# A change to a kernel

A Trainium2 kernel in raw Bass. Each change is traced through the code before it is run; then its result is given, and at the end why.

## The inputs

From the reference program:

~~~python
D_MODEL = 1024
BATCH = 1
SEQ = 256
DEPTH = 4
CHUNK = 64
QBLOCK = 128
ROPE_THETA = 10000.0
EPS = 1e-6
N_MIXERS = 3
N_A = (DEPTH + 2) // 3
N_B = (DEPTH + 1) // 3
N_C = DEPTH // 3
A_WIDTH = D_MODEL
CONV_WIDTH = 3
B_HEADS = 16
B_HEAD_DIM = 64
B_WIDTH = B_HEADS * B_HEAD_DIM
IDX_HEADS = 8
IDX_DIM = 64
IDX_ROPE_DIM = 32
TOPK_MAX = 256
B_IN_COLS = 4 * B_WIDTH + IDX_HEADS * IDX_DIM + IDX_DIM + IDX_HEADS
C_HEADS = 16
C_Q_LORA = 384
C_KV_LORA = 256
C_NOPE = 64
C_ROPE = 32
C_V = 64
C_QK = C_NOPE + C_ROPE
C_WIDTH = C_HEADS * C_V
C_IN_COLS = C_Q_LORA + C_KV_LORA + C_ROPE + C_WIDTH
DEPTH_2 = 2
N_MIXERS_2 = 2
EXPAND = 2
D_INNER = EXPAND * D_MODEL
POOL_WINDOWS = (2, 4, 8, 16)
N_POOL_GROUPS = len(POOL_WINDOWS)
POOL_GROUP_DIM = D_INNER // N_POOL_GROUPS
SB_HEADS = 16
SB_QK_DIM = 64
SB_V_DIM = D_INNER // SB_HEADS
SB_QK_WIDTH = SB_HEADS * SB_QK_DIM
Q_BLOCK = 128
RMS_EPS = 1e-6
N_POOL_LAYERS = (DEPTH_2 + 1) // 2
N_SB_LAYERS = DEPTH_2 // 2
def setup_inputs(seed=0):
    out = dict(first_inputs(seed))
    for name, value in second_inputs(seed + 1).items():
        if name != "x":
            out[name + "_2"] = value
    return out
def setup_inputs(seed=0):
    import zlib
    import numpy as np
    out = dict(_drawn_inputs(seed))
    spreads = {}
    factors = {'b_norm': 2.781,
     'b_q_norm': 8.0,
     'b_k_norm': 8.0,
     'c_norm': 8.0,
     'c_q_lat_norm': 8.0,
     'c_kv_lat_norm': 8.0,
     'c_q_norm': 8.0,
     'c_k_norm': 8.0,
     'norm_g_2': 4.042,
     'pool_scale_2': 7.192,
     'norm_f_2': 2.712}
    for name, (base, spread) in spreads.items():
        noise = np.random.default_rng([zlib.crc32(name.encode()), seed]).standard_normal(out[name].shape)
        drawn = base * np.exp(spread * noise) if base else spread * noise
        out[name] = __import__('jax').numpy.asarray(drawn.astype(out[name].dtype))
    for name, factor in factors.items():
        out[name] = (out[name] * factor).astype(out[name].dtype)
    return out
~~~

## The kernel

This version passes the check below. Parts that the changes do not touch are left out, as marked.

~~~python
from contextlib import ExitStack
import numpy as np
import concourse.bass as bass
from concourse import mybir
F32 = mybir.dt.float32
F32R = mybir.dt.float32r
I32 = mybir.dt.int32
ACT = mybir.ActivationFunctionType
ALU = mybir.AluOpType
ds = bass.ds
P = 128
D = 1024
T = 256
NK = D // P
NT = T // P
SLOT = 4096
EPS = 1e-6
NEG = -1.0e30
HIDDEN = -1.0e38
TAKEN = -3.0e38
TOPK = 64
HEADS = 16
W384 = 384
# ... lines 24 to 26 left out
A0, B0, C0, A1, P0, S0, END = 0, 10, 22, 32, 42, 58, 74
# ... lines 28 to 48 left out
        self.eng, self.sem, self.n, self.reg, self.per = eng, sem, 0, None, 0
# ... lines 50 to 59 left out
def build(nc, a, out):
    ctx = ExitStack()
    with ctx:
# ... lines 63 to 65 left out
        def put(name, shape, dt=F32):
# ... lines 67 to 70 left out
        raw = [put(f"raw{i}", [P, SLOT]) for i in range(2)]
        whi = [put(f"whi{i}", [P, SLOT], F32R) for i in range(2)]
        wlo = [put(f"wlo{i}", [P, SLOT], F32R) for i in range(2)]
        xT = put("xT", [P, NK, T])
        xh_at = base[0]
        xh, xl = put("xh", [P, NK, T], F32R), put("xl", [P, NK, T], F32R)
# ... lines 77 to 97 left out
        score = at("score", [P, W384], F32, arena_at + 37 * tile_bytes)
# ... lines 99 to 124 left out
        pick = put("pick", [P, W384])
        r = put("r", [P, T])
        r2 = put("r2", [P, T])
        rT = put("rT", [P, 8])
# ... lines 129 to 141 left out
        acc = ctx.enter_context(nc.psum_tensor("acc", [P, 4, 512], F32))
        aux = ctx.enter_context(nc.psum_tensor("aux", [P, 4, 512], F32))
        sems = {}
        def sem(name):
            if name not in sems:
                sems[name] = ctx.enter_context(nc.semaphore(name))
            return sems[name]
        landed = [sem("landed0"), sem("landed1")]
        hi_ready, lo_ready = sem("hi_ready"), sem("lo_ready")
        unit_done = sem("unit_done")
# ... lines 152 to 176 left out
        def q_signal(e):
            return (("q_psum", 1), ("q_psum", 2), ("q_psum", 3), ("unit_done", C0 + 5),
                    ("q_psum", 4), ("unit_done", C0 + 6), ("q_psum", 5), ("unit_done", C0 + 7))[e]
        def k_square(e):
            return arena[:, 44 + e % 4, :]
        def turn_bank(i):
            if i < 12:
                return (aux[:, 0, :], aux[:, 1, :], acc[:, 2, :], acc[:, 3, :])[i % 4]
            return (acc[:, 1, :], acc[:, 2, :], acc[:, 3, :], acc[:, 1, :])[i - 12]
        def turn_out(i):
            t = 16 + 2 * i if i < 8 else 2 * (i - 8)
            return arena[0:96, t:t + 2, :], (G_CK if i < 8 else G_CQ)
        def heads96(bank):
            return bank[0:96, :].rearrange("p (n t) -> p n t", n=2)
# ... lines 191 to 197 stand in the diff
            return (acc[:, t, 0:512], acc[:, 2 + t, 0:T], aux[:, 2 + t, 0:T])[piece]
        FINAL = (slice(0, 512), slice(512, 768), slice(768, 1024))
        def aux_tile(n):
            return aux[:, n // 2, (n % 2) * T:(n % 2) * T + T]
# ... lines 202 to 224 left out
        def free_slot(eng, u):
            eng.wait_ge(lo_ready, 2 * u - 2)
        @block.sync
        def _(sp):
            def load(u, pieces):
                if u >= 2:
                    free_slot(sp, u)
                for dst, src in pieces:
                    sp.dma_start(dst, src).then_inc(landed[u % 2], 16)
# ... lines 234 to 245 left out
            def conv_layer(u0, j):
# ... lines 247 to 255 left out
                def step(b, f, guard):
                    dst = slot(b, 8, 512)
                    if guard is not None:
                        sp.wait_ge(lo_ready, guard)
                    for s in range(4):
                        sp.dma_start(dst[:, :, s * P:s * P + P], src[s][:, :, ds(f * P, P)])\
                            .then_inc(landed[b], 16)
# ... lines 263 to 313 left out
            sp.wait_ge(unit_done, S0 + 12)
# ... lines 315 to 321 left out
        def _(act):
# ... lines 323 to 345 left out
            def first_quarter(u, q):
                c = slice(1024 * q, 1024 * q + 1024)
                act.wait_ge(sem(f"first_in{q}" if u == 0 else f"second_in{q}"), 32)
                A(whi[u][:, c], raw[u][:, c], ACT.Copy).then_inc(sem("first_hi") if q % 2 == 0 else hi_ready, 1)
            def split_half(b, lo, hi, third=False):
                A(whi[b][:, lo:hi], (raw_third if third else raw[b])[:, lo:hi], ACT.Copy).then_inc(hi_ready, 1)
            def split_quarter(u, q):
                if q == 0:
                    act.wait_ge(landed[u % 2], 64 * (u // 2))
                    act.wait_ge(unit_done, u - 1)
                c = half_cut(u)[1] // 4
                ins = A(whi[u % 2][:, c * q:c * q + c], raw[u % 2][:, c * q:c * q + c], ACT.Copy)
                if q % 2:
                    ins.then_inc(hi_ready, 1)
            def split(u, part=(0, 1)):
                cut, end = half_cut(u)
                if 0 in part:
                    act.wait_ge(landed[u % 2], 64 * (u // 2))
                    if u >= 2:
                        act.wait_ge(unit_done, u - 1)
                    split_half(u % 2, 0, cut)
                if 1 in part:
                    split_half(u % 2, cut, end)
# ... lines 369 to 380 left out
            def root(m, log=False):
                act.wait_ge(sem("ms_ready"), m + 1)
                if log:
                    me.link(A(rT[:, 2:4], rT[:, 0:2], ACT.Ln))
                    A(rT[:, 4:6], rT[:, 2:4], ACT.Exp, scale=-0.5).then_inc(sem("sd_ready"), 1)
                    return
                A(rT[:, 2:4], rT[:, 0:2], ACT.Sqrt).then_inc(sem("sd_ready"), 1)
            def y_high(count, dst, src):
                act.wait_ge(sem("y_ready"), count)
                A(dst, src, ACT.Copy).then_inc(sem("yh_ready"), 1)
            y_count = [0]
            def conv_layer(u0, m):
                cgS, zr, sz, yA = (arena[:, n, :] for n in (10, 12, 14, 17))
                def step(b, i, j, u):
                    act.wait_ge(unit_done, u + 1)
                    A(cgS, acc_tile(b, 1), ACT.Copy).then_inc(sem("cg_ready"), 1)
                    act.wait_ge(landed[b], i * 64 + 64 * (u0 // 2 + 1))
# ... lines 398 to 403 left out
                    A(yh[:, ds(j, 1), :], yA, ACT.Copy).then_inc(sem("yh_ready"), 1)
# ... lines 405 to 415 left out
                first_quarter(1, q)
            act.wait_ge(sem("angle_ready"), 2)
            for s in range(2):
                A(trig[:, s, :, :], work[:, 2 + s, 0:96].rearrange("p (t c) -> p t c", t=NT), ACT.Sin)\
# ... lines 420 to 429 stand in the diff
                    if j >= 4:
                        act.wait_ge(sem("turned"), j - 3)
                    A(raw_slot(j), acc[:, 2 * (TOKEN_UNITS[e] % 2) + j % 2, :], ACT.Copy, scale=rT[:, 4 + j % 2:5 + j % 2])\
                        .then_inc(sem("tok_raw"), 1)
            def token_squares(e):
                for j in (2 * e, 2 * e + 1):
                    act.wait_ge(sem("tok_raw"), j + 1)
                    if j >= 4:
                        act.wait_ge(sem("square_used"), j - 3)
                    A(square_slot(j), raw_slot(j), ACT.Square).then_inc(sem("tok_square"), 1)
            def token_out(e):
                for j in (2 * e, 2 * e + 1):
                    act.wait_ge(sem("turned"), j + 1)
                    t0, t = TOKEN_TILES[e], j % 2
                    A(arena[:, t0:t0 + 4, t * P:t * P + P], turned_bank(j).rearrange("p (n t) -> p n t", n=4), ACT.Copy)\
                        .then_inc(sem("tok_out"), 1)
            def half_root(g):
# ... lines 447 to 456 stand in the diff
            act.wait_ge(sem("ki_row"), 1)
            for t in range(NT):
                A(kis[:, t, 0:64], acc[:, 3, 72 * t:72 * t + 64], ACT.Copy, scale=rT[:, 4 + t:5 + t])
# ... lines 460 to 504 stand in the diff
            silu(24, 4, 1)
            def softmax_heads(layer):
                nc.scalar.preload_act_table_set("natural_log_exp_and_others")
                h0 = HEADS * layer
                y_count[0] += 8
# ... lines 510 to 517 stand in the diff
                        A(L[:, 0:P], L[:, 0:P], ACT.Exp, bias=st[:, 0:1], scale=nf[:, i:i + 1], accum_out=st[:, 2:3])\
                            .then_inc(sem("exp_ready"), 1)
                        A(L[:, P:W384], L[:, P:W384], ACT.Exp, bias=st[:, 1:2], scale=nf[:, HEADS + i:HEADS + i + 1],
                          accum_out=st[:, 3:4]).then_inc(sem("exp_ready"), 1)
                    if 2 <= i <= HEADS + 1:
# ... lines 523 to 526 left out
                        A(work[:, 2 + h % 2, :], aux[:, 2 + h % 2, 0:W384], ACT.Copy)\
                            .then_inc(sem("pt_ready"), 1)
                    if layer == 0 and i in SPARSE_SPLITS:
# ... lines 530 to 547 left out
            def turn_copy(i):
                act.wait_ge(sem("head_turned"), i + 1)
                dst, gain = turn_out(i)
                A(dst, heads96(turn_bank(i)), ACT.Copy, scale=G[0:96, gain:gain + 1]).then_inc(sem("turn_out_a"), 1)
# ... lines 552 to 564 left out
            act.wait_ge(unit_done, C0 + 2)
# ... lines 566 to 573 left out
            A(lat[:, 0, 0:336], acc[:, 2, 0:336], ACT.Copy, scale=lfac[:, 2:3]).then_inc(sem("lat_a"), 1)
# ... lines 575 to 583 left out
            for c in range(4):
# ... lines 585 to 588 left out
                A(kfull[2 * (c // 2)][:, h:h + 4, 0:64], src[:, :, 0:64], ACT.Copy).then_inc(sem("k_raw_a"), 1)
# ... lines 590 to 601 left out
            for c in range(4):
# ... lines 603 to 606 left out
                A(qraw[2 * g][:, h:h + 4, :], src, ACT.Copy).then_inc(sem("q_out_a"), 1)
# ... lines 608 to 636 left out
            for i, (kind, g) in enumerate(POOL_UNITS):
# ... lines 638 to 648 left out
                if (kind, g) in (("z", 0), ("mix", 0), ("mix", 1), ("mix", 2)):
                    n = g + (kind == "mix")
                    act.wait_ge(sem("pooled"), n + 1)
                    A(ph[:, :, :], pad[2][:, :, 16:16 + T], ACT.Copy).then_inc(sem("ph_ready"), 1)
# ... lines 653 to 700 left out
            act.wait_ge(sem("rt_ready"), 7)
# ... lines 702 to 708 left out
        def _(dve):
            me = Chain(dve, sem("dve_chain"))
            V = nc.vector
            TT, TS, STT = V.tensor_tensor, V.tensor_scalar, V.scalar_tensor_tensor
            def split_half(b, lo, hi, third=False):
                TT(wlo[b][:, lo:hi], (raw_third if third else raw[b])[:, lo:hi], whi[b][:, lo:hi].bitcast(F32),
                   ALU.subtract).then_inc(lo_ready, 1)
            def first_quarter(u, q):
# ... lines 717 to 719 left out
                else:
                    dve.wait_ge(hi_ready, 2 * u + q // 2 + 1)
                TT(wlo[u][:, c], raw[u][:, c], whi[u][:, c].bitcast(F32), ALU.subtract)\
                    .then_inc(sem("first_lo") if q % 2 == 0 else lo_ready, 1)
            def split_quarter(u, q):
                if q % 2 == 0:
                    dve.wait_ge(hi_ready, 2 * u + 1 + q // 2)
# ... lines 727 to 729 left out
                if q % 2:
                    ins.then_inc(lo_ready, 1)
            def split(u, part=(0, 1)):
                cut, end = half_cut(u)
                if 0 in part:
                    dve.wait_ge(hi_ready, 2 * u + 1)
                    split_half(u % 2, 0, cut)
                if 1 in part:
                    dve.wait_ge(hi_ready, 2 * u + 2)
                    split_half(u % 2, cut, end)
            def renorm(m, gain):
                for c in range(5):
                    if c < 4:
# ... lines 743 to 746 left out
                        elif m:
                            dve.wait_ge(unit_done, (A0, B0, C0, A1, P0, S0, END)[m])
# ... lines 749 to 753 left out
                        else:
                            TT(dst, src, dst, ALU.add).then_inc(sem("x_ready"), 1)
                    if c and gain is not None:
                        dve.wait_ge(sem("x_ready"), 4 * m + c)
                        for n in (2 * c - 2, 2 * c - 1):
                            dve.wait_ge(sem("xh_ready"), 8 * m + n + 1)
                            STT(xl[:, n, :], xT[:, n, :], G[:, gain + n:gain + n + 1], xh[:, n, :].bitcast(F32),
                                ALU.mult, ALU.subtract).then_inc(sem("xl_ready"), 1)
                    if m == 0 and c:
                        first_quarter(0, c - 1)
            def token_squares(m):
                dve.wait_ge(sem("sq_ready"), 2 * m + 2)
                me.link(TT(arena[:, 0:4, :], arena[:, 0:4, :], arena[:, 4:8, :], ALU.add))
                me.link(TT(arena[:, 0:2, :], arena[:, 0:2, :], arena[:, 2:4, :], ALU.add))
                TT(arena[:, 0, :], arena[:, 0, :], arena[:, 1, :], ALU.add).then_inc(sem("sq_sum"), 1)
            def newton(x, ms, t):
                me.link(TT(t, x, x, ALU.mult))
                me.link(STT(t, t, -0.5, ms, ALU.mult, ALU.mult))
                return STT(x, t, 1.5, x, ALU.add, ALU.mult)
            def factor(m, square=False, spread=True, log=False):
                dve.wait_ge(sem("ssq_done"), m + 1)
                TS(rT[:, 0:2], aux[:, 0, 0:2], 1.0 / D, EPS, ALU.mult, ALU.add).then_inc(sem("ms_ready"), 1)
                dve.wait_ge(sem("ms_ready"), m + 1)
                dve.wait_ge(sem("sd_ready"), m + 1)
                if not log:
                    me.link(V.reciprocal(rT[:, 4:6], rT[:, 2:4]))
                newton(rT[:, 4:6], rT[:, 0:2], rT[:, 6:8]).then_inc(sem("rt_ready"), 1)
                if spread:
                    spread_copy(m, square)
# ... lines 783 to 790 left out
            def take(u, t, name, scale=None, s=None, space=acc):
                dve.wait_ge(unit_done, u + 1)
# ... lines 793 to 806 left out
            V.tensor_copy(G[:, 16:G_COLS], aux[:, 2, 16:G_COLS]).then_inc(sem("g_ready"), 1)
            dve.wait_ge(sem("g_ready"), 1)
            factor(0, square=True)
            def conv_layer(u0, j2, k):
# ... lines 811 to 814 left out
                def step(b, j, u):
                    dve.wait_ge(unit_done, u + 1)
# ... lines 817 to 820 left out
                    dve.wait_ge(hi_ready, u * 2 + 5)
# ... lines 822 to 826 left out
                    me.link(STT(c1, upad[:, 0:T], col(w0, j), c1, ALU.mult, ALU.add))
                    dve.wait_ge(hi_ready, u * 2 + 6)
# ... lines 829 to 835 left out
                    for b in range(2):
                        step(b, i * 2 + b, i * 2 + (u0 + b))
                me.leave(3)
            conv_layer(A0, 0, 0)
# ... lines 840 to 847 stand in the diff
                    t, n = j % 2, 16 if e == 0 else 32
                    dve.wait_ge(sem("tok_raw"), j + 1)
                    if j >= 2:
                        dve.wait_ge(sem("tok_done"), j - 1)
                    raw, turn = by_head(raw_slot(j)), by_head(turn_slot(j))
                    sin = idx_tab[:, 1, t, :] if e == 0 else qk_tab[:, 1 - e % 2, 1, t, :]
                    TT(turn[:, :, 0:n], raw[:, :, n:2 * n], over_heads(sin[:, 0:n]), ALU.mult)
                    TT(turn[:, :, n:2 * n], raw[:, :, 0:n], over_heads(sin[:, n:2 * n]), ALU.mult)\
                        .then_inc(sem("tok_turn"), 1)
            def token_sums(e):
                for j in (2 * e, 2 * e + 1):
                    c = HEADS * (j % 2) + 8 * (e // 3)
                    dve.wait_ge(sem("tok_square"), j - 1)
                    V.tensor_reduce(hf[:, 0, 1 - e % 2, c:c + 8], by_head(square_slot(j)), mybir.AxisListType.X, ALU.add)\
                        .then_inc(sem("square_used"), 1)
            def half_mean(g):
                dve.wait_ge(sem("square_used"), 4 * g + 4)
                TS(half_heads(0, g), half_heads(0, g), 1 / 64, EPS, ALU.mult, ALU.add).then_inc(sem("hmB_ready"), 1)
            def half_factor(g):
                dve.wait_ge(sem("hrB_ready"), g + 1)
                me.link(newton(half_heads(1, g), half_heads(0, g), half_heads(2, g)))
                q = fqB.rearrange("p (t g h) -> p t g h", t=NT, g=2)[:, :, g, :]
                nq = nf[:, :].rearrange("p (t g h) -> p t g h", t=NT, g=2)[:, :, g, :]
                me.link(TS(q, q, 64 ** -0.5, None, ALU.mult))
                TS(nq, q, -1.0, None, ALU.mult).then_inc(sem("hfB_ready"), 1)
            split(B0 + 2, (1,))
            token_turn(0)
# ... lines 875 to 877 left out
            me.link(TS(wi[:, :, :], wi[:, :, :], float(8 ** -0.5 * 64 ** -0.5), None, ALU.mult))
            TT(ki_b[:, :, 0:16], kis[:, :, 16:32], idx_tab[:, 1, :, 0:16], ALU.mult)
            me.link(TT(ki_b[:, :, 16:32], kis[:, :, 0:16], idx_tab[:, 1, :, 16:32], ALU.mult))
            me.link(TT(kis[:, :, 0:32], kis[:, :, 0:32], idx_tab[:, 0, :, :], ALU.mult))
# ... lines 882 to 893 stand in the diff
                    if h == 0:
                        ins = TS(score[:, lo:hi], src[:, lo:hi], w, None, ALU.mult)
                    else:
                        ins = STT(score[:, lo:hi], src[:, lo:hi], w, score[:, lo:hi], ALU.mult, ALU.add)
                    if t == 0:
                        ins.then_inc(sem("idx_half"), 1)
                    else:
# ... lines 901 to 936 stand in the diff
                dve.wait_ge(sem("yl_ready"), gate_n[0])
                TT(ytmp[:, :], o, arena[:, z0 + t, :], ALU.mult).then_inc(sem("y_ready"), 1)
                gate_n[0] += 1
            gate_n = [8]
            def softmax_heads(layer, bias, z0):
                h0 = HEADS * layer
                for i in range(HEADS + 4):
                    if layer == 0 and i == 10:
                        take(B0 + 9, 28, "z_raw")
                    if layer == 1 and i == 10:
# ... lines 947 to 978 left out
            dve.wait_ge(lo_ready, 2 * (B0 + 11) + 2)
# ... lines 980 to 982 left out
            def turn_copy(i):
                dve.wait_ge(sem("head_turned"), i + 1)
                dst, gain = turn_out(i)
                TS(dst, heads96(turn_bank(i)), G[0:96, gain:gain + 1], None, ALU.mult).then_inc(sem("turn_out_v"), 1)
            def latent_low(n):
                gain = G_KVL + n - 3 if n >= 3 else G_QL + n
                STT(yl[:, n, :], aux_tile(n - 3) if n >= 3 else acc_tile(1, n), G[:, gain:gain + 1],
                    yh[:, n, :].bitcast(F32), ALU.mult, ALU.subtract).then_inc(sem("latl_ready"), 1)
            split(C0 + 2, (0,))
            factor(2, spread=False, log=True)
            dve.wait_ge(sem("rt_ready"), 3)
# ... lines 994 to 1001 left out
            TS(lms[:, :], lms[:, :], EPS, None, ALU.add).then_inc(sem("lat_ms"), 1)
# ... lines 1003 to 1012 left out
            TS(lat[:, 1, 0:336], acc[:, 3, 0:336], lfac[:, 3:4], None, ALU.mult).then_inc(sem("lat_v"), 1)
# ... lines 1014 to 1023 left out
            def k_factor(g):
                dve.wait_ge(sem("k_root"), g + 1)
                newton(c_heads(1, 1, g), c_heads(0, 1, g), c_heads(2, 1, g)).then_inc(sem("k_factor"), 1)
# ... lines 1027 to 1058 left out
            for c in range(4):
# ... lines 1060 to 1072 left out
                if c % 2:
                    dve.wait_ge(sem("q_summed"), 4 * g + 4)
                    TS(c_heads(0, 0, g), c_heads(0, 0, g), 1 / 96, EPS, ALU.mult, ALU.add).then_inc(sem("q_ms"), 1)
# ... lines 1076 to 1087 left out
            dve.wait_ge(lo_ready, 2 * (C0 + 9) + 2)
# ... lines 1089 to 1099 left out
            def pool_y_low(g):
                dve.wait_ge(sem("yh_ready"), 32 + g + 1)
                rows = slice(4 * (g % 2), 4 * (g % 2) + 4)
                hi, lo = (yh, yl) if g < 2 else (y2h, y2l)
                TT(lo[:, rows, :], arena[:, 39:43, :], hi[:, rows, :].bitcast(F32), ALU.subtract)\
                    .then_inc(sem("yl_ready"), 1)
            for i, (kind, g) in enumerate(POOL_UNITS):
                dve.wait_ge(unit_done, P0 + i + 1)
# ... lines 1108 to 1150 left out
            for i in range(HEADS + 3):
                if 1 <= i <= HEADS:
# ... lines 1153 to 1155 left out
                    STT(l, work[:, h % 2, :], 0.0, l, ALU.max, ALU.add).then_inc(sem("sp_ready"), 1)
                if i < HEADS:
# ... lines 1158 to 1160 left out
                    TT(work[:, i % 2, :], aux[:, i % 2, 0:W384], mask[:, :], ALU.add).then_inc(sem("zs_ready"), 1)
# ... lines 1162 to 1195 left out
            STT(rT[:, 0:2], lss[:, 4:6], 1.0 / D, lss[:, 6:8], ALU.mult, ALU.add).then_inc(sem("ms_ready"), 1)
            weighted(2)
            dve.wait_ge(sem("ms_ready"), 7)
            dve.wait_ge(sem("sd_ready"), 7)
            newton(rT[:, 4:6], rT[:, 0:2], rT[:, 6:8]).then_inc(sem("rt_ready"), 1)
            dve.wait_ge(sem("rt_ready"), 7)
# ... lines 1202 to 1206 left out
        def _(pool):
            TT, TS = nc.gpsimd.tensor_tensor, nc.gpsimd.tensor_scalar
# ... lines 1209 to 1258 left out
            def token_squares(m):
                pool.wait_ge(sem("sq_ready"), 2 * m + 2)
                me.link(TT(arena[:, 0:4, :], arena[:, 0:4, :], arena[:, 4:8, :], ALU.add))
                me.link(TT(arena[:, 0:2, :], arena[:, 0:2, :], arena[:, 2:4, :], ALU.add))
                TT(arena[:, 0, :], arena[:, 0, :], arena[:, 1, :], ALU.add).then_inc(sem("sq_sum"), 1)
# ... lines 1264 to 1280 left out
            for half in range(2):
                c = slice(16 * half, 16 * half + 16)
                nc.gpsimd.tensor_copy(idx_tab[:, 0, :, c], cosI).then_inc(sem("tab_ready"), 1)
                TS(idx_tab[:, 1, :, c], sinI, 1.0 if half else -1.0, None, ALU.mult).then_inc(sem("tab_ready"), 1)
# ... lines 1285 to 1294 left out
            def token_rope(j):
                e, t = j // 2, j % 2
                pool.wait_ge(sem("tok_turn"), j + 1)
                raw, turn = by_head(raw_slot(j)), by_head(turn_slot(j))
                if e == 0:
                    raw, turn = raw[:, :, 0:32], turn[:, :, 0:32]
# ... lines 1301 to 1315 left out
            def y_parts(hi, lo):
                pool.wait_ge(sem("y_ready"), yl_n[0] + 1)
                nc.gpsimd.tensor_copy(hi, ytmp[:, :]).then_inc(sem("yh_ready"), 1)
                y_low(lo, ytmp[:, :], hi)
            def attention_low(u):
                for t in range(NK):
                    y_parts(yh[:, t, :], yl[:, t, :])
                    if t in (4, 5):
                        c = slice(1024 * (t - 2), 1024 * (t - 2) + 1024)
                        pool.wait_ge(hi_ready, 2 * u + 2)
                        TT(wlo[u % 2][:, c], raw[u % 2][:, c], whi[u % 2][:, c].bitcast(F32), ALU.subtract)\
                            .then_inc(lo_ready if t == 5 else sem("low_quarter"), 1)
# ... lines 1328 to 1344 left out
            for g in range(2):
                for t in range(NT):
# ... lines 1347 to 1352 left out
                    TT(q, q, qturn[:, :, :], ALU.add).then_inc(sem("q_done"), 1)
# ... lines 1354 to 1363 left out
            for g in range(4):
                pool.wait_ge(sem("xb_taken"), 2 * g + 2)
                src = 0
                for n in range(ORDER[g] + 1):
                    w, lo = 2 ** n, 2 ** (n + 1) - 1
# ... lines 1369 to 1375 left out
                TT(pad[2][:, :, mid], pad[src][:, :, mid], pad[0][:, :, mid], ALU.subtract).then_inc(sem("pooled"), 1)
                pool.wait_ge(sem("ph_ready"), g + 1)
                TT(pl[:, :, :], pad[2][:, :, mid], ph[:, :, :].bitcast(F32), ALU.subtract).then_inc(sem("pl_ready"), 1)
# ... lines 1379 to 1382 left out
            for h in range(HEADS):
                hi, lo = (yh[:, h], yl[:, h]) if h < 8 else (ySh[:, h - 8], ySl[h // 4 - 2][:, h % 4])
# ... lines 1385 to 1387 left out
        def _(pe):
# ... lines 1389 to 1397 left out
            def unit(u, tiles, h, l, before=None, k0=0, first=True, part=None):
                K, C = unit_shape(u)
                wh, wl = w_view(u, K, C)
                ka, kn = part or (0, K)
                for k in range(ka, ka + kn):
                    if u < 2 and k % 4 == 0:
                        pe.wait_ge(sem("first_lo"), 2 * u + k // 4 + 1)
                    if u < 2 and k % 4 == 2:
                        pe.wait_ge(lo_ready, 2 * u + k // 4 + 1)
                    if u >= 2 and k == 0:
                        pe.wait_ge(lo_ready, 2 * u + 1)
                    if u >= 2 and k == (K + 1) // 2:
                        pe.wait_ge(lo_ready, 2 * u + 2)
                    if before:
                        before(k)
                    for n, (o, c, m) in enumerate(tiles):
                        ins = three(o, wh[:, k, c:c + m], wl[:, k, c:c + m], h[:, k0 + k, :], l[:, k0 + k, :],
                                    first and k == 0 and n % 2 == 0)
                if ka + kn == K:
                    ins.then_inc(unit_done, 1)
            def in_tiles(s):
                return [(acc_tile(s, n), P * n, P) for n in range(4)]
# ... lines 1420 to 1426 left out
            def square_sums(m):
# ... lines 1428 to 1437 left out
                ins.then_inc(sem("ssq_done"), 1)
# ... lines 1439 to 1443 left out
            def spread(m):
                pe.wait_ge(sem("rt_ready"), m + 1)
# ... lines 1446 to 1448 left out
            def out_unit(u, k0, h, l, wait, first):
                unit(u, [(aux_tile(n), P * n, P) for n in range(NK)], h, l, wait, k0=k0, first=first)
            def last_out_unit(u, k0, h, l, before):
                wh, wl = w_view(u, 4, 1024)
                pe.wait_ge(lo_ready, 2 * u + 2)
# ... lines 1454 to 1460 left out
                ins.then_inc(unit_done, 1)
# ... lines 1462 to 1473 left out
            def transpose_parameters():
# ... lines 1475 to 1477 left out
                nc.tensor.transpose(aux[:, 2, P:P + 18], grow[0:18, 1, :], ident[0:18, 0:18]).then_inc(sem("g_psum"), 1)
# ... lines 1479 to 1481 left out
            def conv_layer(u0, m, k, y0):
                unit(u0, in_tiles(0), xh, xl, x_wait(m))
# ... lines 1484 to 1486 left out
                with pe.Fori(1, 4) as i:
                    for b in range(2):
                        pe.wait_ge(sem("acc_free"), i * 2 + (8 * k + b - 1))
                        for kt in range(8):
                            if kt in (0, 4):
                                pe.wait_ge(lo_ready, i * 4 + (2 * (u0 + b) + 1 + kt // 4))
                            for n in range(4):
                                ins = three(acc_tile(b, n), whv[b][:, kt, P * n:P * n + P],
                                            wlv[b][:, kt, P * n:P * n + P], xh[:, kt, :], xl[:, kt, :],
                                            kt == 0 and n % 2 == 0)
                        ins.then_inc(unit_done, 1)
                out_pair(u0 + 8, y0)
            conv_layer(A0, 0, 0, 0)
            def token_unit(u, before=None, part=(0, 8)):
# ... lines 1501 to 1507 stand in the diff
                    for t in range(NT):
                        tok = slice(t * P, t * P + P)
                        ins = three(acc[:, 2 * (u % 2) + t, 0:c_], xh[:, k, tok], xl[:, k, tok], wh[:, k, :],
                                    wl[:, k, :], k == 0)
                if sum(part) == 8:
                    ins.then_inc(unit_done, 1)
            def turn_tokens(e):
                for j in (2 * e, 2 * e + 1):
# ... lines 1516 to 1522 stand in the diff
            def spread_at(m, at):
                def before(k):
                    if k == at:
                        spread(m)
                return before
            token_unit(B0, x_wait(1))
            square_sums(1)
            unit(B0 + 1, [(acc[0:72, 2, 0:T], 0, 72)], xh, xl)
            def taken(name, count):
                pe.wait_ge(sem(name), count)
            def ki_rows(k):
                if k == 2:
                    spread(1)
                if k == 4:
                    taken("ki_flat", 1)
                    for t in range(NT):
# ... lines 1539 to 1551 stand in the diff
                    taken("ki_out", 1)
                    taken("tok_out", 2)
                if h >= 2:
                    pe.wait_ge(sem("idx_relu"), h - 1)
                t, rows = 32 + h // 2, slice(64 * (h % 2), 64 * (h % 2) + 64)
# ... lines 1557 to 1562 stand in the diff
                        turn_tokens(at[k])
                return before
# ... lines 1565 to 1579 stand in the diff
                    if k in (0, 4):
                        pe.wait_ge(lo_ready, 2 * u + 1 + k // 4)
                    for t in range(NT):
                        tok = slice(t * P, t * P + P)
                        ins = three(acc[:, 2 * s + t, :], xh[:, k, tok], xl[:, k, tok], wh[:, k, :],
                                    wl[:, k, :], k == 0)
                if k0 + kn == 8:
                    ins.then_inc(unit_done, 1)
# ... lines 1588 to 1600 left out
            def attention_out(u, y0, k, half):
                wh, wl = w_view(u, 4, 1024)
                if k % 2 == 0:
                    pe.wait_ge(lo_ready, 2 * u + 1 + k // 2)
# ... lines 1605 to 1609 left out
                if k == 3 and half == 1:
                    ins.then_inc(unit_done, 1)
# ... lines 1612 to 1626 left out
            def turn_heads(i):
                if 4 <= i < 12:
                    taken("turn_out_v" if i % 2 else "turn_out_a", (i - 4) // 2 + 1)
                elif i > 12:
# ... lines 1631 to 1635 left out
                        ins = nc.tensor.transpose(o[0:96, T * n + t * P:T * n + t * P + P], src[t][:, 2 * (i % 4) + n, :], ident)
                ins.then_inc(sem("head_turned"), 1)
            def paired_heads(layer, q, k, v, filler):
                h0 = HEADS * layer
                for j in range(HEADS // 2 + 2):
# ... lines 1641 to 1648 stand in the diff
                                taken("turn_out_v", 5)
                        for i in (2 * j, 2 * j + 1):
                            mm(aux[:, i % 2, 0:P], q(i)[:, 0:P], k(i)[:, 0:P], True)
                        for i in (2 * j, 2 * j + 1):
                            mm(aux[:, i % 2, P:W384], q(i)[:, P:T], k(i), True).then_inc(sem("s_psum"), 1)
                    if j >= 2:
                        t = j - 2
                        pe.wait_ge(sem("pt_ready"), h0 + 2 * t + 2)
                        if t:
                            pe.wait_ge(sem("y_ready"), 8 + 8 * layer + t)
                        if layer == 0 and t in (0, 4):
                            taken("v_ready", 2 + t // 2)
                        for n, (c, p) in enumerate(((0, slice(0, T)), (P, slice(T, W384)))):
                            for h in (2 * t, 2 * t + 1):
                                o = acc[64 * (h % 2):64 * (h % 2) + 64, 0, T * (t % 2):T * (t % 2) + T]
                                ins = mm(o[:, c:T], v[:, n, 64 * h:64 * h + 64], work[:, 2 + h % 2, p], n == 0)
                                if n:
# ... lines 1666 to 1673 stand in the diff
                            if h >= 2:
                                pe.wait_ge(sem("pt_ready"), h0 + h - 1)
                            for n in range(3):
                                ins = nc.tensor.transpose(aux[:, 2 + h % 2, n * P:n * P + P],
                                                          logit_buf(h)[0][:, n * P:n * P + P], ident)
                            ins.then_inc(sem("pt_psum"), 1)
                    filler(2 * j + 1)
            def attention_last_out(u, y0):
# ... lines 1682 to 1684 left out
                pe.wait_ge(lo_ready, 2 * u + 4)
# ... lines 1686 to 1692 left out
                ins.then_inc(unit_done, 1)
# ... lines 1694 to 1713 left out
            token_unit(C0, x_wait(2))
            token_unit(C0 + 1, sums_late)
            unit(C0 + 2, [(aux_tile(4 + n), P * n, P) for n in range(4)], xh, xl, latent_turns)
            def latent_event(e, u, n0, kn, c, width):
                wh, wl = w_view(u, *unit_shape(u))
                tok = slice(e % 2 * P, e % 2 * P + P)
                for k in range(kn):
                    if c == 0 and e % 2 == 0 and k in (0, (kn + 1) // 2):
                        pe.wait_ge(lo_ready, 2 * u + 1 + (k > 0))
# ... lines 1723 to 1775 left out
            unit(S0, in_tiles(0), xh, xl, x_wait(5))
# ... lines 1777 to 1787 left out
            def stick_out(u, kt, half):
                wh, wl = w_view(u, 4, 1024)
                if half == 0 and kt % 2 == 0:
                    pe.wait_ge(lo_ready, 2 * u + 1 + kt // 2)
                h = 4 * (u - S0 - 12) + kt
                pe.wait_ge(sem("yl_ready"), 36 + h + 1)
                hi, lo = (yh[:, h, :], yl[:, h, :]) if h < 8 else (ySh[:, h - 8, :], ySl[h // 4 - 2][:, h % 4, :])
# ... lines 1795 to 1798 left out
                if kt == 3 and half == 1:
                    ins.then_inc(unit_done, 1)
            for i in range(HEADS + 2):
                if i < HEADS and i % 2 == 0:
# ... lines 1803 to 1806 left out
                    for h in (i, i + 1):
                        mm(aux[:, h % 2, T:W384], k(h)[:, P:T], q(h)[:, P:T], True).then_inc(sem("z_psum"), 1)
                if 1 <= i <= HEADS:
# ... lines 1810 to 1816 left out
                    mm(o[:, T:W384], tri, sp[:, T:W384], False).then_inc(sem("c_psum"), 1)
# ... lines 1818 to 1837 left out
                if i >= 2:
                    h = i - 2
                    pe.wait_ge(sem("a_ready"), h + 1)
                    pe.wait_ge(sem("v_ready"), 4 + 2 * (h // 4 + 1))
# ... lines 1842 to 1847 left out
                    mm(o[:, P:T], vS[:, 1, P * h:P * h + P], w[:, T:W384], False).then_inc(sem("sb_pv"), 1)
# ... lines 1849 to 1861 left out
            pe.wait_ge(lo_ready, 2 * u + 2)
            pe.wait_ge(sem("yl_ready"), 52)
            for n in range(NK):
# ... lines 1865 to 1869 left out
                if n == NK - 1:
                    ins.then_inc(unit_done, 1)
# ... lines 1872 to 1897 left out
~~~

## The check

Each version is built for the chip and then run in the instruction-level simulator with its race detector on. The run must end, and the outputs must be finite and agree with the reference within bounds. A version can fail by a data race, a semaphore race, a deadlock, NaN or inf, wrong values, a read of memory that it has not written, or a refusal by the build. The simulator fills memory that was never written with NaN and refuses most reads of bytes that still belong to an earlier tile.

## Change 1, to the kernel above

~~~diff
--- before.py
+++ after.py
@@ -191,7 +191,7 @@
         TOKEN_UNITS = (B0, B0 + 2, B0 + 3, B0 + 4, B0 + 5)
         TOKEN_TILES = (32, 0, 8, 4, 12)
         def turned_bank(j):
-            return aux[:, 2 + j % 2, :] if j < 8 else acc[:, 1, :]
+            return aux[:, 2 + j % 2, :]
         def logit_buf(h):
             return work[:, (0, 1, 4, 5)[h % 4], :], stat[:, h % 4, :]
         def final_bank(piece, t):
@@ -420,10 +420,17 @@
                     .then_inc(sem("trig_ready"), 1)
             root(0)
             conv_layer(A0, 0)
+            nc.scalar.preload_act_table_set("natural_log_exp_and_others")
             renorm(1, G_B)
             split(B0 + 1)
-            root(1)
-            nc.scalar.preload_act_table_set("natural_log_exp_and_others")
+            def first_half(u):
+                act.wait_ge(landed[u % 2], 64 * (u // 2))
+                act.wait_ge(unit_done, u - 1)
+                for q in range(2):
+                    c = slice(1024 * q, 1024 * q + 1024)
+                    A(whi[u % 2][:, c], raw[u % 2][:, c], ACT.Copy).then_inc(hi_ready if q else sem("quarter_hi"), 1)
+            first_half(B0 + 2)
+            root(1, log=True)
             def token_raw(e):
                 act.wait_ge(unit_done, TOKEN_UNITS[e] + 1)
                 for j in (2 * e, 2 * e + 1):
@@ -447,10 +454,9 @@
                 act.wait_ge(sem("hmB_ready"), g + 1)
                 me.link(A(half_heads(1, g), half_heads(0, g), ACT.Ln))
                 A(half_heads(1, g), half_heads(1, g), ACT.Exp, scale=-0.5).then_inc(sem("hrB_ready"), 1)
-            split(B0 + 2, (0,))
+            split(B0 + 2, (1,))
             act.wait_ge(sem("rt_ready"), 2)
             token_raw(0)
-            split(B0 + 2, (1,))
             act.wait_ge(unit_done, B0 + 2)
             A(kif[:, :], acc[0:72, 2, 0:T], ACT.Copy).then_inc(sem("ki_flat"), 1)
             split(B0 + 3, (0,))
@@ -460,45 +466,47 @@
                 A(wi[:, t, :], acc[:, 3, 72 * t + 64:72 * t + 72], ACT.Copy, scale=rT[:, 4 + t:5 + t])\
                     .then_inc(sem("ki_raw"), 1)
             split(B0 + 3, (1,))
-            token_raw(1)
-            split(B0 + 4, (0,))
             act.wait_ge(sem("ki_turned"), 1)
             A(arena[:, 36, :], aux[:, 0, 0:T], ACT.Copy).then_inc(sem("ki_out"), 1)
             token_out(0)
-            token_squares(1)
-            split(B0 + 4, (1,))
-            token_raw(2)
+            token_raw(1)
             for h in range(8):
                 act.wait_ge(sem("idx_s"), h + 1)
                 if h >= 2:
                     act.wait_ge(sem("idx_used"), h - 1)
                 A(relu[h % 2][:, :], aux[:, h % 2, 0:W384], ACT.Relu).then_inc(sem("idx_relu"), 1)
                 if h == 1:
-                    split(B0 + 5, (0,))
-                if h == 3:
-                    token_squares(2)
-                if h == 5:
-                    split(B0 + 5, (1,))
+                    split(B0 + 4, (0,))
+                if h == 2:
+                    token_squares(1)
+                if h == 4:
+                    split(B0 + 4, (1,))
+            token_raw(2)
+            split(B0 + 5, (0,))
+            token_squares(2)
+            token_out(1)
+            split(B0 + 5, (1,))
             half_root(0)
             token_raw(3)
             split(B0 + 6, (0,))
             token_squares(3)
-            token_out(1)
+            token_out(2)
             split(B0 + 6, (1,))
             token_raw(4)
             split(B0 + 7, (0,))
             token_squares(4)
-            token_out(2)
             split(B0 + 7, (1,))
+            token_out(3)
             half_root(1)
-            token_out(3)
-            split(B0 + 8)
+            split(B0 + 8, (0,))
             def values(v, u, n, s):
                 act.wait_ge(unit_done, u + 1)
                 for t in range(NT):
                     A(v[:, t, 512 * n:512 * n + 512], acc[:, 2 * s + t, :], ACT.Copy,
                       scale=rT[:, 4 + t:5 + t]).then_inc(sem("v_ready"), 1)
             values(vB, B0 + 6, 0, 0)
+            split(B0 + 8, (1,))
+            token_out(4)
             def silu(t, n, count):
                 act.wait_ge(sem("z_raw"), count)
                 A(arena[:, t:t + n, :], arena[:, t:t + n, :], ACT.Silu).then_inc(sem("z_ready"), 1)
@@ -510,8 +518,6 @@
                 for i in range(HEADS + 2):
                     if layer == 0 and i == 4:
                         values(vB, B0 + 8, 1, 1)
-                    if layer == 0 and i == 2:
-                        token_out(4)
                     if i < HEADS:
                         L, st = logit_buf(i)
                         act.wait_ge(sem("logits"), h0 + i + 1)
@@ -840,8 +846,23 @@
             split(A0 + 10)
             renorm(1, G_B)
             split(B0 + 1)
-            factor(1, spread=False)
-            split(B0 + 2, (0,))
+            def mean_square(m):
+                dve.wait_ge(sem("ssq_done"), m + 1)
+                TS(rT[:, 0:2], aux[:, 0, 0:2], 1.0 / D, EPS, ALU.mult, ALU.add).then_inc(sem("ms_ready"), 1)
+            def first_half(u):
+                for q in range(2):
+                    c = slice(1024 * q, 1024 * q + 1024)
+                    if q == 0:
+                        dve.wait_ge(sem("quarter_hi"), 1)
+                    else:
+                        dve.wait_ge(hi_ready, 2 * u + 1)
+                    TT(wlo[u % 2][:, c], raw[u % 2][:, c], whi[u % 2][:, c].bitcast(F32), ALU.subtract)\
+                        .then_inc(lo_ready if q else sem("quarter_lo"), 1)
+            mean_square(1)
+            first_half(B0 + 2)
+            dve.wait_ge(sem("ms_ready"), 2)
+            dve.wait_ge(sem("sd_ready"), 2)
+            newton(rT[:, 4:6], rT[:, 0:2], rT[:, 6:8]).then_inc(sem("rt_ready"), 1)
             dve.wait_ge(sem("tab_ready"), 12)
             def token_turn(e):
                 for j in (2 * e, 2 * e + 1):
@@ -882,12 +903,8 @@
             me.link(TT(kis[:, :, 0:32], kis[:, :, 0:32], ki_b[:, :, :], ALU.add))
             V.tensor_copy(kis[:, :, 64:P], kis[:, :, 0:64]).then_inc(sem("ki_done"), 1)
             split(B0 + 3, (1,))
-            split(B0 + 4, (0,))
             token_turn(1)
-            split(B0 + 4, (1,))
-            token_sums(1)
-            token_turn(2)
-            for h in range(8):
+            def index_head(h):
                 dve.wait_ge(sem("idx_relu"), h + 1)
                 for t, (lo, hi) in enumerate(((0, P), (P, W384))):
                     w, src = wi[:, t, h:h + 1], relu[h % 2]
@@ -901,36 +918,53 @@
                         ins.then_inc(sem("idx_used"), 1)
                 dve.wait_ge(sem("idx_half"), h + 1)
                 dve.wait_ge(sem("idx_used"), h + 1)
-                if h == 2:
-                    split(B0 + 5, (0,))
-                if h == 4:
-                    token_sums(2)
-                    half_mean(0)
-                if h == 6:
-                    split(B0 + 5, (1,))
-            half_factor(0)
-            def top64(lo, hi):
+            def hide(lo, hi):
                 s = score[:, lo:hi]
                 me.link(STT(s, mask[:, lo:hi], HIDDEN / NEG, s, ALU.mult, ALU.add))
-                for _ in range(TOPK // 8):
+            def take_largest(lo, hi, rounds):
+                s = score[:, lo:hi]
+                for _ in range(rounds):
                     me.link(V.max(top8[:, :], s))
                     me.link(V.match_replace(s, top8[:, :], s, TAKEN))
-                TS(pick[:, lo:hi], s, (HIDDEN + TAKEN) / 2, NEG, ALU.is_gt, ALU.mult).then_inc(sem("picked"), 1)
+            def chosen(lo, hi):
+                TS(pick[:, lo:hi], score[:, lo:hi], (HIDDEN + TAKEN) / 2, NEG, ALU.is_gt, ALU.mult).then_inc(sem("picked"), 1)
+            for h in range(8):
+                index_head(h)
+                if h == 2:
+                    split(B0 + 4, (0,))
+                if h == 4:
+                    token_sums(1)
+                if h == 5:
+                    split(B0 + 4, (1,))
             dve.wait_ge(sem("mask_in"), 16)
-            top64(0, P)
+            hide(0, P)
+            take_largest(0, P, 3)
+            token_turn(2)
+            split(B0 + 5, (0,))
+            token_sums(2)
+            half_mean(0)
+            take_largest(0, P, 2)
+            half_factor(0)
+            split(B0 + 5, (1,))
+            take_largest(0, P, 3)
+            chosen(0, P)
+            token_turn(3)
             split(B0 + 6, (0,))
-            token_turn(3)
             token_sums(3)
             split(B0 + 6, (1,))
-            top64(P, W384)
+            hide(P, W384)
+            take_largest(P, W384, 3)
+            token_turn(4)
             split(B0 + 7, (0,))
-            token_turn(4)
             token_sums(4)
             half_mean(1)
             split(B0 + 7, (1,))
             half_factor(1)
+            take_largest(P, W384, 5)
+            chosen(P, W384)
             split(B0 + 8)
             take(B0 + 7, 24, "z_raw")
+            dve.wait_ge(sem("picked"), 2)
             def gate(t, z0, o, n, gates):
                 dve.wait_ge(sem("pv_done"), n)
                 dve.wait_ge(sem("z_ready"), gates)
@@ -1501,7 +1535,9 @@
                 k_, c_ = unit_shape(u)
                 wh, wl = w_view(u, k_, c_)
                 for k in range(part[0], part[0] + part[1]):
-                    if k in (0, 4):
+                    if u == B0 + 2 and k in (0, 2):
+                        pe.wait_ge(lo_ready if k else sem("quarter_lo"), 2 * u + 1 if k else 1)
+                    elif k in (0, 4):
                         pe.wait_ge(lo_ready, 2 * u + 1 + k // 4)
                     if before:
                         before(k)
@@ -1516,7 +1552,7 @@
                     pe.wait_ge(sem("tok_done"), j + 1)
                     o = turned_bank(j)
                     if j >= 2:
-                        pe.wait_ge(sem("tok_out"), j if j >= 9 else j - 1)
+                        pe.wait_ge(sem("tok_out"), j - 1)
                     for n in range(4):
                         ins = nc.tensor.transpose(o[:, P * n:P * n + P], raw_slot(j)[:, P * n:P * n + P], ident)
                     ins.then_inc(sem("turned"), 1)
@@ -1539,13 +1575,11 @@
                         ins = nc.tensor.transpose(acc[:, 3, 72 * t:72 * t + 72], kif[:, t * P:t * P + P],
                                                   ident[0:72, 0:72])
                     ins.then_inc(sem("ki_row"), 1)
-            def ki_turn(k):
-                if k == 2:
+                if k == 7:
                     taken("ki_done", 1)
                     for t in range(NT):
                         ins = nc.tensor.transpose(aux[:, 0, t * P:t * P + P], kis[:, t, :], ident)
                     ins.then_inc(sem("ki_turned"), 1)
-                if k == 4:
                     turn_tokens(0)
             def index_scores(h):
                 if h == 0:
@@ -1557,6 +1591,14 @@
                 o = aux[:, h % 2, :]
                 mm(o[:, 0:P], arena[rows, t, 0:P], arena[rows, 36, 0:P], True)
                 mm(o[:, P:W384], arena[rows, t, P:T], arena[rows, 36, :], True).then_inc(sem("idx_s"), 1)
+            def index_first(k):
+                if k:
+                    index_scores(k - 1)
+            def index_last(k):
+                if k == 0:
+                    index_scores(7)
+                if k == 3:
+                    turn_tokens(1)
             def turn_at(at):
                 def before(k):
                     if k in at:
@@ -1565,15 +1607,15 @@
             taken("tok_raw", 2)
             token_unit(B0 + 2, ki_rows)
             taken("ki_raw", 2)
-            token_unit(B0 + 3, ki_turn)
+            token_unit(B0 + 3, index_first)
             taken("tok_raw", 4)
-            token_unit(B0 + 4, index_scores)
+            token_unit(B0 + 4, index_last)
             taken("tok_raw", 6)
-            token_unit(B0 + 5, turn_at({2: 1}))
+            token_unit(B0 + 5, turn_at({5: 2}))
             taken("tok_raw", 8)
-            token_unit(B0 + 6, turn_at({4: 2}))
+            token_unit(B0 + 6, turn_at({4: 3}))
             taken("tok_raw", 10)
-            unit(B0 + 7, in_tiles(1), xh, xl, turn_at({4: 3}))
+            unit(B0 + 7, in_tiles(1), xh, xl, turn_at({6: 4}))
             def v_unit(u, s, k0=0, kn=8):
                 wh, wl = w_view(u, 8, 512)
                 for k in range(k0, k0 + kn):
@@ -1641,8 +1683,6 @@
                     if j < HEADS // 2:
                         if j:
                             pe.wait_ge(sem("logits"), h0 + 2 * j)
-                        if layer == 0 and j == 4:
-                            taken("tok_out", 10)
                         if layer == 1:
                             taken("turn_out_v" if j % 2 else "turn_out_a", (8 + j) // 2 + 1)
                             if j == 0:
@@ -1666,8 +1706,7 @@
                                     ins.then_inc(sem("pv_done"), 1)
                     filler(2 * j)
                     if layer == 0 and j == 1:
-                        taken("v_ready", 2)
-                        turn_tokens(4)
+                        taken("tok_out", 10)
                     if 1 <= j <= HEADS // 2:
                         for h in (2 * j - 2, 2 * j - 1):
                             pe.wait_ge(sem("p_ready"), h0 + h + 1)
~~~

### Trace

**Step 1. Hunks in order.**
- `turned_bank`: j=8,9 move from acc bank 1 to aux banks 2,3.
- ACT: the table preload moves ahead of `renorm(1)`. New `first_half(B0+2)` uses `quarter_hi` and `hi_ready`. `root(1)` takes its log form.
- ACT: splits, `token_raw`, `token_squares`, `token_out` and `values` are reordered. `token_out(4)` leaves the softmax loop.
- DVE: `factor(1)` becomes `mean_square`, `first_half` (`quarter_lo`) and `newton`.
- DVE: `top64` becomes `hide`, `take_largest` and `chosen`, with token work between them. A `picked` wait is added.
- PE: B0+2 waits at k=0,2,4. The tok_out wait is uniform. `ki_turn` merges into `ki_rows` at k=7, and index scores move to B0+3 and B0+4. Token turns shift, and the `tok_out` and `v_ready` waits in `paired_heads` change.

**Step 2. B0+2 (u=12) quarters.** Are the halves complete before PE reads them?
- ACT waits `unit_done` 11, so B0 (u=10) has left slot 0. It writes columns 0:1024 (`quarter_hi` 1) and 1024:2048 (`hi_ready` 25).
- DVE waits for each, then gives `quarter_lo` 1 and `lo_ready` 25.
- PE at k=0 waits `quarter_lo` 1, at k=2 `lo_ready` 25, and at k=4 falls to `elif`, `lo_ready` 26. With 512 columns per k, 1024 columns are two k rows, so the cuts match.
- The totals per unit stay two, so later counts hold. The raw slot is reloaded only at `lo_ready` 2u-2=26 for u=14, after all four reads.

**Step 3. The log root.**
- ACT writes Ln into rT[2:4] under `me.link`, then Exp into rT[4:6], which raises `sd_ready` to 2.
- DVE waits `ms_ready` 2 and `sd_ready` 2, then `newton` refines 1/sqrt in place. No reciprocal is needed, because Exp(-0.5·Ln) is already the inverse root.
- Could ACT overwrite rT[4:6] while layer 0 still reads it? ACT waits `ms_ready` 2, which follows PE's `ssq_done` 2 and so follows the earlier PE work.
- DVE's `first_half` needs only ACT work placed before `root(1)`, so no cycle arises.

**Step 4. B0+2 with ki inside.** Can PE block at k=7?
- `taken("tok_raw", 2)` needs `token_raw(0)`, which needs `rt_ready` 2. PE at k=4 needs `ki_flat`, which follows `unit_done` 12.
- ACT runs `split(B0+3,(0,))` (`unit_done` 12) and then waits `ki_row`, raised at k=4.
- DVE needs `ki_raw` and gives `ki_done`. PE at k=7 then transposes into aux 0 and turns j=0,1 into aux 2,3. None of these needs `unit_done` 13.
- The accumulation is in acc 0,1 and ki_row is in acc 3, so the banks are disjoint. The spread's destination and its copy are in lines left out; the `ki_done` wait puts the k=7 writes behind DVE work up to that point.

**Step 5. Index scores.**
- B0+3 (banks 2,3) starts after `ki_raw` 2. k=1..7 give heads 0..6; head 7 comes at k=0 of B0+4.
- The first waits `ki_out` 1 and `tok_out` 2. ACT supplies both before `token_raw(1)`, which needs `unit_done` 13, already reached at the end of B0+2.
- Middle trip: head 4 waits `idx_relu` 3, so aux 0 has been read. Last: head 7 waits `idx_relu` 6.
- At k=4 `lo_ready` 28 comes from DVE's `split(B0+3,(1,))`, ahead of `token_turn(1)`.
- B0+4 at k=0 needs `lo_ready` 29, from DVE after head 2. Its `hi_ready` 29 comes from ACT after h=1 (`unit_done` 13). No link passes through head 7.
- DVE after head 4 needs `tok_square` 1,2, which ACT gives after h=2. After head 5 it needs `hi_ready` 30, given after h=4.
- `index_last` at k=3 turns j=2,3 with `tok_out` 1,2. This stretch closes without a cycle.

**Step 6. Tokens 2 to 4.**
- ACT's `token_raw(2)` waits `unit_done` 14 and `turned` 1,2. `token_squares(2)` waits `square_used` 1,2, from the sums inside the loop. `token_out(1)` waits `turned` 3,4 from B0+4 k=3.
- DVE reaches `half_mean(0)` at `square_used` 4. `half_factor(0)` needs `half_root(0)`, whose predecessors need only `turned` 4 and landed data.
- B0+5: `lo_ready` 31 and 32. At k=5 j=4,5 wait `tok_out` 3,4, given by `token_out(1)`.
- ACT's `token_out(2)` needs `turned` 6, hence `lo_ready` 32. DVE raises that right after `half_factor(0)`, so `hi_ready` 34 follows.
- B0+6 at k=4 needs `tok_out` 5,6 and `tok_done` 7,8, the latter from Pool's `token_rope` behind `token_turn(3)`. B0+7 at k=6 needs `tok_out` 7,8, from `token_out(3)`.
- `token_squares(4)` needs `square_used` 5,6, from `token_sums(3)`. `half_factor(1)` needs `half_root(1)` behind `token_out(3)`, which needs B0+6 k=4 and so only `lo_ready` 34, already given.
- ACT's `split(B0+8,(0,))` needs `unit_done` 17, the end of B0+6. `token_out(4)` needs `turned` 10, from B0+7 k=6.

The Pool body of `token_rope` is partly left out; its order over j is not changed.

**Step 7. PSUM reuse.**
- Aux 2,3: j waits `tok_out` j-1, so j-2 has been copied out. For j=9 this is `tok_out` 8.
- Acc pairs: each token unit follows `tok_raw` 2, 4, 6, 8 or 10 for its own pair.
- Softmax transposes into aux 2,3 begin at j=1, after `taken("tok_out", 10)`.
- The removed `v_ready` 2 guarded acc bank 1, no longer the turn target. PV into bank 0 still waits `v_ready` 2 at t=0.
- Head scores in aux 0,1 follow eight relus, since `tok_raw` 6 comes after them on ACT.
- Are heads 8..15 ready at j=4? `tok_out` 10 was taken at j=1, so that removal is covered. Heads 0..7 need e=1,2, covered by `tok_out` 8 in B0+7.

**Step 8. Split top-64.**
- Rounds are 3+2+3=8 and 3+5=8, so 64 values per range as before.
- `hide` follows the `idx_half` and `idx_used` waits. Each `max` and `match_replace` is linked, so a same-engine read-after-write, which the Trainium skill says DRAIN does not protect, is ordered.
- The interleaved token work touches hf, the slots and wlo. `top8` and `score` are not among the printed operands.
- `picked` 2 is waited before softmax.

**Step 9. Slot aliasing.** Do moved squares or turns now meet another buffer? Addresses of raw, square and turn slots are left out. In the earlier order, token-1 sums on DVE could already overlap ACT's relus, and token 3 squares the top-64, so those buffers cannot share bytes there.

**Step 10. Weighing.** No cycle, unguarded bank or changed count was found. The riskiest new access is the turn of j=8,9 into aux 2,3 shortly before softmax uses them; `taken("tok_out", 10)` and the uniform `j - 1` wait close it. Left-out slot addresses and filler lines keep some doubt. The forecast is a pass.

Verdict before the run: it passes the check (chance of passing: 83 in 100).

### Result

The version passed the check. It also gave the right result on a Trainium2 chip.

## Why change 1 passed

A near version failed with a data race:

~~~text
RaceCondition: Single-core race (core 0)
READ(pick_110) without proper synchronization with prior op WRITE(pick_110) which is DVE instruction #236, but this READ is only synchronized with DVE instructions through #235.
[cut]
~~~

From that version to this one:

~~~diff
--- before.py
+++ after.py
@@ -965,4 +965,5 @@
             split(B0 + 8)
             take(B0 + 7, 24, "z_raw")
+            dve.wait_ge(sem("picked"), 2)
             def gate(t, z0, o, n, gates):
                 dve.wait_ge(sem("pv_done"), n)
~~~

The easiest place to break was the second mask range. After the change `chosen(P, W384)` stands behind `half_factor(1)`, close to the softmax work. Its one instruction writes `pick` and raises `picked`; the `me.link` calls cover the `max` and `match_replace` instructions before it, but not this write. `dve.wait_ge(sem("picked"), 2)` closes the gap, because `chosen(0, P)` and `chosen(P, W384)` each raise the semaphore once.

The near version differs by that line alone. Its message says the READ of `pick_110` was synchronized through DVE instruction #235, one short of WRITE #236. Likely #235 is the last linked `match_replace` and #236 the `chosen(P, W384)` write; the reader stands in left-out lines and the printed part of the message does not name its engine.

In the earlier order `top64(P, W384)` ran before `half_mean(1)` and `half_factor(1)`. The wait on `hrB_ready` and the links in `half_factor` came after the write, which likely ordered it.

The rule is the Trainium skill's, on VectorE: the pipeline DRAIN does not make a same-engine read-after-write safe, and a semaphore does. The same page measured one intervening DVE op as enough, and `split(B0 + 8)` and `take` stand between, so harm on a chip without the wait is not shown (not run).

The trace in hindsight. The forecast was right. Step 8 decided it: "`picked` 2 is waited before softmax". It did not say which write would otherwise be unordered, and step 10 named the turns into aux 2,3 as riskiest instead.

False steps:
- Step 6, "need only `turned` 4 and landed data": ACT before `half_root(0)` also waits `unit_done` 14 and `square_used` 2.
- Step 6, "so only `lo_ready` 34": B0+6 also waits `tok_raw` 8, and its turns wait `tok_done` 8 and `tok_out` 6.
- Step 7, "each token unit follows `tok_raw` 2, 4, 6, 8 or 10": B0+3 follows `ki_raw` 2, and 10 guards `unit(B0 + 7, ...)`.
- Step 2, "after all four reads": the raw slot is read six times, in two quarters and one half by ACT and again by DVE; `lo_ready` 26 does follow them all.
- Step 8, "touches hf, the slots and wlo": `half_factor`, which stands between the rounds, also writes `nf`; that is neither `score` nor `top8` by name.

Steps 4, 6 and 9 lean on left-out lines (spread, `token_rope`, slot addresses). The run settles those doubts for this version in the simulator.

To carry over. When DVE work is reordered so that a final unlinked write moves past the waits that used to follow it, check that a semaphore wait still orders that write before its next reader.
